# A change to a kernel

A Trainium2 kernel in Tile. Each change is traced through the code before it is run; then its result is given, and at the end why.

## The inputs

From the reference program:

~~~python
D_MODEL = 1024
BATCH = 1
SEQ = 512
DEPTH = 2
CTX_LEN = 256
GRID_W = 64
HEAD_DIM = 64
N_HEADS_A = 8
N_KV_A = 2
N_HEADS_B = 8
N_KV_B = 2
WINDOW = 128
BLOCK = 128
D_FF = -(-8 * D_MODEL // (3 * 256)) * 256
ROPE_THETA = 10000.0
NORM_EPS = 1e-6
NEG_INF = -1e30
Q_A = N_HEADS_A * HEAD_DIM
KV_A = N_KV_A * HEAD_DIM
Q_B = N_HEADS_B * HEAD_DIM
KV_B = N_KV_B * HEAD_DIM
IN_SIZES = (Q_A, KV_A, KV_A, Q_B, KV_B, KV_B, D_MODEL, D_MODEL)
IN_COLS = Q_A + 2 * KV_A + Q_B + 2 * KV_B + 2 * D_MODEL
kernel_name = "hybrid_dit_window_dense_gqa_prefix"
_drawn_inputs = setup_inputs
def setup_inputs(seed: int = 0) -> dict:
    key = jax.random.key(seed)
    ks = jax.random.split(key, 20)
    f32 = jnp.float32
    nrm = lambda k, shape, s: jax.random.normal(k, shape, f32) * s
    return {
        "x": nrm(ks[0], (BATCH, SEQ, D_MODEL), 1.0),
        "c": nrm(ks[1], (BATCH, D_MODEL), 1.0),
        "ctx": nrm(ks[2], (BATCH, CTX_LEN, D_MODEL), 1.0),
        "c_ctx": nrm(ks[3], (D_MODEL,), 1.0),
        "w_ada": nrm(ks[4], (DEPTH, D_MODEL, 6 * D_MODEL), 0.5 * D_MODEL ** -0.5),
        "b_ada": nrm(ks[5], (DEPTH, 6 * D_MODEL), 0.01),
        "norm1_g": 1.0 + nrm(ks[6], (DEPTH, D_MODEL), 0.02),
        "norm2_g": 1.0 + nrm(ks[7], (DEPTH, D_MODEL), 0.02),
        "w_in": nrm(ks[8], (DEPTH, D_MODEL, IN_COLS), D_MODEL ** -0.5),
        "q_norm_g": 1.0 + nrm(ks[9], (DEPTH, HEAD_DIM), 0.02),
        "k_norm_g": 1.0 + nrm(ks[10], (DEPTH, HEAD_DIM), 0.02),
        "sink_a": nrm(ks[11], (DEPTH, N_HEADS_A), 0.5),
        "w_proj_a": nrm(ks[12], (DEPTH, Q_A, D_MODEL), Q_A ** -0.5),
        "w_proj_b": nrm(ks[13], (DEPTH, Q_B, D_MODEL), Q_B ** -0.5),
        "w_out": nrm(ks[14], (DEPTH, D_MODEL, D_MODEL), D_MODEL ** -0.5),
        "w_ffn_gate": nrm(ks[15], (DEPTH, D_MODEL, D_FF), D_MODEL ** -0.5),
        "w_ffn_up": nrm(ks[16], (DEPTH, D_MODEL, D_FF), D_MODEL ** -0.5),
        "w_ffn_down": nrm(ks[17], (DEPTH, D_FF, D_MODEL), D_FF ** -0.5),
        "final_norm_g": 1.0 + nrm(ks[18], (D_MODEL,), 0.02),
    }
def setup_inputs(seed=0):
    import zlib
    import numpy as np
    out = dict(_drawn_inputs(seed))
    spreads = {}
    factors = {'ctx': 3.101,
     'b_ada': 4.69,
     'norm1_g': 8.0,
     'norm2_g': 6.491,
     'q_norm_g': 8.0,
     'k_norm_g': 8.0,
     'sink_a': 8.0,
     'final_norm_g': 2.905}
    for name, (base, spread) in spreads.items():
        noise = np.random.default_rng([zlib.crc32(name.encode()), seed]).standard_normal(out[name].shape)
        drawn = base * np.exp(spread * noise) if base else spread * noise
        out[name] = __import__('jax').numpy.asarray(drawn.astype(out[name].dtype))
    for name, factor in factors.items():
        out[name] = (out[name] * factor).astype(out[name].dtype)
    return out
~~~

## The kernel

This version passes the check below. Parts that the changes do not touch are left out, as marked.

~~~python
from collections import deque
from contextlib import ExitStack
import numpy as np
import concourse.bacc as bacc
import concourse.bass as bass
import concourse.tile as tile
from concourse import mybir
from concourse.bass_utils import run_bass_kernel_spmd
from concourse.masks import make_identity
F32 = mybir.dt.float32
F32R = mybir.dt.float32r
BF16 = mybir.dt.bfloat16
AF = mybir.ActivationFunctionType
ALU = mybir.AluOpType
AX = mybir.AxisListType
P = 128
D = 1024
KD = D // P
SEQ = 512
CTX = 256
TOK = SEQ + CTX
DEPTH = 2
HD = 64
GRID_W = 64
DFF = 2816
NF = DFF // P
GROUPS = ((0, 7), (7, 7), (14, 8))
UNITS = 34
ADA_RATE = 0.35
FAST = (True, True)
PLAIN = 2
ROPE_LATER = ((0.0, 9.0, 12.0, 5.0), (0.0, 0.0, 0.0, 6.0))
AHEAD = 7
SLOTS = 5
EPS = 1e-6
BIG = 1e30
SCALE = HD ** -0.5
C_QA, C_KA, C_VA, C_QB, C_KB, C_VB, C_GA, C_GB = 0, 512, 640, 768, 1280, 1408, 1536, 2560
SHUF = [(i + 16) % 32 for i in range(32)]
class Weights:
    def __init__(self, nc, pool, ahead):
        self.nc, self.pool, self.ahead = nc, pool, ahead
        self.todo = []
        self.raw = {}
        self.done = {}
        self.at = 0
        self.aux = None
    def add(self, ap):
        self.todo.append(ap)
    def load(self, i):
        if i < len(self.todo) and i not in self.raw and i not in self.done:
            ap = self.todo[i]
            n = ap.shape[1]
            t = self.pool.tile([P, 1024], F32, name=f"wf{i}", tag="wf", bufs=3)
            self.nc.sync.dma_start(out=t[:, :n], in_=ap)
            self.raw[i] = (t, n)
    def split(self, i, engine=None, tiles=None):
# ... lines 58 to 63 left out
        high = lambda: self.nc.scalar.activation(hi[:, :n], t[:, :n], AF.Copy)
        low = lambda: (engine or (self.nc.vector if self.aux is None else self.nc.gpsimd)).tensor_tensor(lo[:, :n], t[:, :n], hi[:, :n], ALU.subtract)
# ... lines 66 to 89 left out
        up = es.enter_context(tc.tile_pool(name="up", bufs=UNITS))
        wp = es.enter_context(tc.tile_pool(name="wp", bufs=3))
        sp = es.enter_context(tc.tile_pool(name="sp", bufs=4))
        psS = es.enter_context(tc.tile_pool(name="psS", bufs=2, space=bass.MemoryType.PSUM))
# ... lines 94 to 97 left out
def drain(gen):
    for _ in gen:
        pass
class Kernel:
    def __init__(self, tc, nc, a, cst, up, wp, sp, psS, psM):
        self.tc, self.nc, self.a = tc, nc, a
        self.cst, self.up, self.wp, self.sp, self.psS, self.psM = cst, up, wp, sp, psS, psM
# ... lines 105 to 109 left out
        self.rate = 1
# ... lines 111 to 114 left out
    def unit(self, s, dt=F32):
        return self.up.tile([P, TOK], dt, name=self.nm(s), tag="u")
# ... lines 117 to 121 left out
        return self.psS.tile([P, 1024], F32, name=self.nm(s), tag="s")
    def small(self, s, shape, bufs=4, dt=F32):
# ... lines 124 to 129 left out
            self.late.pop(0)[2]()
    def defer(self, us, fn):
        self.n += 1
        self.late.append((self.clock + us, self.n, fn))
        self.late.sort(key=lambda t: t[:2])
    def flush(self):
        while self.late:
            self.late.pop(0)[2]()
    def background(self, n=None):
        for _ in range(self.rate if n is None else n):
            for dot in self.bgload:
                dot()
            self.bgload = self.bg.popleft()() if self.bg else ()
    def split(self, src, hi, lo):
        self.nc.scalar.activation(hi, src, AF.Copy)
        self.nc.vector.tensor_tensor(lo, src, hi, ALU.subtract)
    def weight_order(self, l):
        a, W = self.a, self.W
        idx = {m: i for i, m in enumerate([0, 1, 2, 3, 4, 6, 7, 8, 9, 10] + list(range(12, 28)))}
        win = lambda m: W.add(a["w_in"][l, idx[m]])
        for m in (4, 0, 1, 2):
            win(m)
        for m in range(2):
            W.add(a["w_v"][l, m])
        for m in (3, *range(12, 20), 10, 6, 7, 8, 9, *range(20, 28)):
            win(m)
        for m in range(8):
            W.add(a["w_proj"][l, m])
        for _ in range(2):
            for m in range(8):
                W.add(a["w_out"][l, m])
        if FAST[l]:
            for f in range(2 * PLAIN):
                W.add(a["w_gu"][l, f])
        for g, (f0, fn) in enumerate(GROUPS):
            for f in range(2 * f0, 2 * (f0 + fn)):
                if not FAST[l]:
                    W.add(a["w_gu"][l, f])
            for _ in range(2 if g == len(GROUPS) - 1 else 1):
                for m in range(8):
                    W.add(a[f"w_dn{g}"][l, m])
    def run(self):
        nc, a = self.nc, self.a
        self.xg = self.tc.dram_tile([16, P, TOK], F32, name="gate_scratch")
        self.xs = self.tc.dram_tile([KD, P, TOK], F32, name="x_scratch")
# ... lines 175 to 179 left out
        self.xt = [self.unit("x") for _ in range(KD)]
# ... lines 181 to 209 left out
    def first(self, tiles, fourth):
# ... lines 211 to 232 left out
        def prep(i, low=nc.vector):
            hi, lo = (v.rearrange("p (a b) -> p a b", a=2) for v in prep_tiles())
            t = raw.pop(i)
            nc.scalar.activation(hi, t, AF.Copy)
# ... lines 237 to 262 left out
        def finish(half, j):
# ... lines 264 to 269 left out
            for s in range(2):
                m = self.mod[0][s][:, f:f + 4]
                nc.vector.tensor_tensor(m, cv[:, :, s], self.bada[:, 0, f:f + 4], ALU.add)
                if j == 1:
                    nc.vector.scalar_tensor_tensor(m, m, 1.0, self.cols[:, 0, 0, 4 * half:4 * half + 4], ALU.add, ALU.mult)
# ... lines 275 to 303 left out
        rb = self.unit("rbs")
# ... lines 305 to 313 left out
        times, affine, high, low = self.norm_steps(0, 0, 0, TOK, rb)
# ... lines 315 to 319 left out
        times(0)
# ... lines 321 to 326 left out
        times(1)
# ... lines 328 to 332 left out
        for i, (w, (chunks, evac)) in enumerate(zip(ws, tiles)):
            wide = self.wide("d") if i == 2 else None
            for c, (c0, c1) in enumerate(chunks):
# ... lines 336 to 346 left out
        times(2)
# ... lines 348 to 356 left out
        times(3, nc.gpsimd)
# ... lines 358 to 365 left out
        times(4, nc.gpsimd)
        times(5)
        finish(1, 0)
        affine(4)
        times(6)
        high(4)
        low(4)
        times(7)
# ... lines 374 to 378 left out
        self.W.split(3, tiles=prep_tiles())
# ... lines 380 to 386 left out
        for c in fourth[0]:
            drain(self.job(w, c, fourth[1]))
# ... lines 389 to 391 left out
    def ada(self, l, f, both):
# ... lines 393 to 395 left out
        def dot(s):
            junk = self.wp.tile([P, 1024], BF16, name=self.nm("junk"), tag="junk", bufs=1)
            acc = self.small("acc", [P, 1])
            nc.vector.scalar_tensor_tensor(junk, t, 1.0, self.crow[:, s, :], ALU.mult, ALU.mult, accum_out=acc)
            nc.vector.tensor_tensor(self.mod[l][s][:, f:f + 1], acc, self.bada[:, l, f:f + 1], ALU.add)
        return [lambda s=s: dot(s) for s in range(2 if both else 1)]
    def ada_scale(self, l, j, s):
        c = self.mod[l][s][:, (1 + 3 * j) * KD:(2 + 3 * j) * KD]
        self.nc.vector.scalar_tensor_tensor(c, c, 1.0, self.cols[:, l, j, :], ALU.add, ALU.mult)
    def square(self, k, c0, c1, eng=None):
        nc = self.nc
        x = self.xt[k][:, c0:c1]
        if k == 0:
            self.sq = None
            if c0 == 0:
                self.ssq = self.unit("ssq")
            nc.scalar.activation(self.ssq[:, c0:c1], x, AF.Square)
        else:
            t = self.unit("sq")
# ... lines 415 to 418 left out
            (eng or nc.gpsimd).tensor_tensor(self.ssq[:, c0:c1], self.ssq[:, c0:c1], t[:, c0:c1], ALU.add)
    def rstd_cols(self, ps, n, width, out):
        nc = self.nc
        v = self.small("rv", [P, 12])
        nc.scalar.activation(v[:, :n], ps, AF.Identity, bias=self.eps, scale=1.0 / width)
        nc.gpsimd.tensor_tensor(out, v[:, :n], self.mhalf[:, :n], ALU.pow)
    def stats(self, c0, c1):
# ... lines 426 to 428 left out
        for t in range(nt):
            parts = [self.ssq] + ([self.sq] if self.sq else [])
            for i, q in enumerate(parts):
# ... lines 432 to 440 left out
    def norm_steps(self, l, j, c0, c1, rb):
# ... lines 442 to 446 left out
        def times(i, eng=nc.vector):
            t[i] = self.unit("t")
            eng.tensor_tensor(t[i][:, c0:c1], xt[i][:, c0:c1], rb[:, :c1 - c0], ALU.mult)
        def affine(i, eng=nc.gpsimd):
            for s, (t0, t1) in enumerate(((0, SEQ), (SEQ, TOK))):
                b0, b1 = max(c0, t0), min(c1, t1)
                if b1 > b0:
                    x = t[i][:, b0:b1]
                    scale, shift = (self.mod[l][s][:, k * KD + i:k * KD + i + 1] for k in (1 + 3 * j, 3 * j))
                    if eng is nc.scalar:
                        eng.activation(x, x, AF.Identity, bias=shift, scale=scale)
                    else:
                        eng.tensor_scalar(x, x, scale, shift, ALU.mult, ALU.add)
        def high(i):
            if c0 == 0:
                hh[i], hl[i] = self.unit("hh", F32R), self.unit("hl", F32R)
            nc.scalar.activation(hh[i][:, c0:c1], t[i][:, c0:c1], AF.Copy)
        def low(i):
            nc.vector.tensor_tensor(hl[i][:, c0:c1], t[i][:, c0:c1], hh[i][:, c0:c1], ALU.subtract)
        return times, affine, high, low
    def norm(self, l, j, c0, c1, pace):
        def one():
            r = self.stats(c0, c1)
            self.defer(2.0, lambda: two(r))
        def two(r):
            times, affine, high, low = self.norm_steps(l, j, c0, c1, self.spread(r, c0, c1))
            def step(i):
                if i < KD:
                    times(i)
                    affine(i)
                if 1 <= i <= KD:
                    high(i - 1)
                if i >= 2:
                    low(i - 2)
            for i in range(KD + 2):
                self.defer(0.4 + pace * i, lambda i=i: step(i))
        self.defer(2.2, one)
# ... lines 484 to 496 left out
    def job(self, w, chunk, evac, xs=None, pre=None):
# ... lines 498 to 503 left out
        for k, (a, i, b) in enumerate(xs):
            us = self.mm3(ps, w, (a[i], b[i]), k, c0, c1, k == 0, k == len(xs) - 1)
            self.pe(us)
            yield us
        if pre:
            pre()
        evac(ps, c0, c1)
    def dense(self, chunks, evac, xs=None):
        w = self.weight()
        for c in chunks:
            yield from self.job(w, c, evac, xs)
    def dense_first(self, tiles):
        ws = [self.weight(2 - i) for i in range(3)]
        for i in range(max(len(c) for c, _ in tiles)):
            if i:
                self.flush()
            jobs = [self.job(w, chunks[i], evac, pre=self.W.prepare if i else None) for w, (chunks, evac) in zip(ws, tiles) if i < len(chunks)]
            if i:
                for _ in range(6):
                    for job in jobs[:2]:
                        yield next(job)
# ... lines 525 to 536 stand in the diff
            self.nc.tensor.matmul(st[:, 2 * t:2 * t + 2], sq[:, t * P:(t + 1) * P], self.blk, start=True, stop=True)
        self.rstd_cols(st[:, :2 * (n // P)], 2 * (n // P), HD, r)
    def q_tile(self, l, mx, m, n):
        nc = self.nc
        x = self.unit("q")
        self.Q[mx][m] = x
        sq = self.unit("qsq") if mx else None
        nt = n // P
        def evac(ps, c0, c1):
            if mx:
                nc.scalar.activation(sq[:, c0:c1], ps, AF.Square)
                nc.scalar.activation(x[:, c0:c1], ps, AF.Copy, scale=self.qkg[:, l, 0:1])
            else:
                nc.scalar.activation(x[:, c0:c1], ps, AF.Copy, scale=-SCALE)
            if c1 < n:
                return
# ... lines 553 to 562 stand in the diff
            self.defer(3.0, scale)
        def scale():
            r = self.rq[:, m, :nt, :]
            nc.vector.tensor_scalar(r, r, SCALE, None, ALU.mult)
            nc.vector.tensor_scalar(self.nrq[:, m, :nt, :], r, -1.0, None, ALU.mult)
        return evac
    def k_tile(self, l, mx):
        nc = self.nc
        x = self.unit("k")
        sq = self.unit("ksq") if mx else None
        def evac(ps, c0, c1):
            if mx:
                nc.scalar.activation(sq[:, c0:c1], ps, AF.Square)
                nc.scalar.activation(x[:, c0:c1], ps, AF.Copy, scale=self.qkg[:, l, 1:2])
            else:
                nc.scalar.activation(x[:, c0:c1], ps, AF.Copy)
            if c1 == TOK:
                if mx:
                    self.defer(1.5, stat)
                else:
                    self.rope(x)
                    self.defer(6.0, done)
        def stat():
            r = self.small("rk", [P, 12])
            self.head_stats(sq, TOK, r)
            self.defer(3.0, lambda: widen(r))
        def widen(r):
            rx = self.unit("rkx")
            nc.vector.tensor_copy(rx.rearrange("p (a d) -> p a d", d=64), r.unsqueeze(2).to_broadcast([P, 12, 64]))
            self.defer(1.6, lambda: scale(rx))
        def scale(rx):
# ... lines 594 to 597 left out
            nc.vector.tensor_tensor(x, x, rb[:, :TOK], ALU.mult)
            self.rope(x)
            self.defer(5.0, done)
        def done():
            self.K[mx] = [(self.unit("kh", F32R), self.unit("kl", F32R)) for _ in range(2)]
            for half in range(2):
                for g in range(2):
# ... lines 605 to 607 left out
                    if half == 0:
                        nc.scalar.activation(hi[r0:r0 + 64], src, AF.Copy)
                        nc.vector.tensor_tensor(lo[r0:r0 + 64], src, hi[r0:r0 + 64], ALU.subtract)
                    else:
                        nc.scalar.activation(hi[r1:r1 + 64], src, AF.Copy)
                        nc.vector.tensor_copy(lo[r1:r1 + 64], lo[r0:r0 + 64])
        return evac
    def v_tiles(self):
        nc = self.nc
        w = [self.weight(2), self.weight(1)]
        self.V = self.vp.tile([P, TOK // P, 4, P], F32R, name=self.nm("v"), tag="v")
        for t in range(TOK // P):
            ps = self.bank("v")
            ts = slice(t * P, (t + 1) * P)
            for k in range(KD):
                wh, wl = w[k // 4]
                ks = slice((k % 4) * 256, (k % 4 + 1) * 256)
                nc.tensor.matmul(ps[:, :256], self.hh[k][:, ts], wl[:, ks], start=(k == 0), stop=False)
                nc.tensor.matmul(ps[:, :256], self.hl[k][:, ts], wh[:, ks], start=False, stop=False)
                nc.tensor.matmul(ps[:, :256], self.hh[k][:, ts], wh[:, ks], start=False, stop=(k == KD - 1))
                self.pe(3 * pe_us(256))
                yield
            self.split(ps[:, :256].rearrange("p (g d) -> p g d", g=4), self.V[:, t, :, 0:64], self.V[:, t, :, 64:128])
# ... lines 631 to 635 left out
    def att_queries(self, u):
# ... lines 637 to 640 left out
        for i in range(2):
            h0, l0 = (0, 64) if i == 0 else (64, 0)
            c = slice(i * P, (i + 1) * P)
            nc.scalar.activation(st[h0:h0 + 64, c], q[h0:h0 + 64], AF.Copy)
            nc.gpsimd.tensor_tensor(st[l0:l0 + 64, c], q[h0:h0 + 64], st[h0:h0 + 64, c], ALU.subtract)
    def att_scores(self, u, i):
# ... lines 647 to 663 left out
        if mx == 0:
# ... lines 665 to 674 left out
                mk = self.mask[:, 3 * P:]
            nc.vector.tensor_tensor_reduce(sv, sv, mk, 1.0, self.nsink[:, c:c + 1], ALU.add, ALU.min, ngm)
        else:
            mxc = self.small("mx", [P, 1], 4)
            nc.vector.tensor_reduce(mxc, s, AX.X, ALU.max)
            nc.vector.tensor_scalar(ngm, mxc, self.nrq[:, hp, n, i:i + 1], None, ALU.mult)
        u[i] = (s, ngm)
    def att_exp(self, u, i):
        nc = self.nc
        l, mx, n, hp = u["l"], u["mx"], u["n"], u["hp"]
        s, ngm = u[i]
        if i == 0:
            u["den"] = self.small("den", [P, 2, 2], 4)
        den = u["den"]
        pt = u["p", i] = self.unit("p")
        sc = self.rq[:, hp, n, i:i + 1] if mx else -1.0
        nc.scalar.activation(pt[:, :len(u["kt"]) * P], s, AF.Exp, bias=ngm, scale=sc, accum_out=den[:, 0, i:i + 1])
# ... lines 692 to 698 stand in the diff
        if u["mx"] == 0:
            nc.vector.tensor_tensor(den[:, 0, :], den[:, 0, :], den[:, 1, :], ALU.add)
# ... lines 701 to 710 stand in the diff
            u["pt"] = [self.pp.tile([P, 6, 256], F32R, name=self.nm("pt"), tag="pt", bufs=4) for _ in range(2)]
        j0 = 2 * c
        jn = min(2, len(u["kt"]) - j0)
        if jn <= 0:
            return None
        ps = self.bank("pt")
        for j in range(jn):
            for i in range(2):
                o = (2 * j + i) * P
                nc.tensor.transpose(ps[:, o:o + P], u["p", i][:, (j0 + j) * P:(j0 + j + 1) * P], self.ident)
        dst = [t[:, j0:j0 + jn, :].rearrange("p a b -> p (a b)") for t in u["pt"]]
        return ps[:, :jn * 256], dst
    def att_values(self, u):
        nc = self.nc
        mx, hp, kt = u["mx"], u["hp"], u["kt"]
        av = u["av"] = self.bank("av")
        for j, t in enumerate(kt):
            v = self.V[:, t, 2 * mx + hp // 2, :]
            for x in range(2):
                nc.tensor.matmul(av[:, :256], v, u["pt"][x][:, j, :], start=(j == 0 and x == 0), stop=(j == len(kt) - 1 and x == 1))
    def att_bottom(self, u):
        u["bot"] = self.tp.tile([64, 256], F32, name=self.nm("bot"), tag="bot", bufs=2)
        self.nc.scalar.activation(u["bot"], u["av"][64:128, :256], AF.Copy)
    def att_sum(self, u):
        n = u["n"]
        y = self.Q[u["mx"]][u["hp"]]
        for i in range(2):
            c = slice(i * P, (i + 1) * P)
            self.nc.vector.tensor_tensor(y[i * 64:(i + 1) * 64, n * P:(n + 1) * P], u["av"][0:64, c], u["bot"][:, c], ALU.add)
    def attention(self, units, tail=()):
        nc = self.nc
        N = len(units)
        at = lambda i: units[i] if 0 <= i < N else None
        aux = []
        credit = 0.0
        for i in range(N + 4):
            credit += ADA_RATE
            a, t, v, y = at(i), at(i - 2), at(i - 3), at(i - 4)
            def high(r):
                if r:
                    nc.scalar.activation(r[1][0], r[0], AF.Copy)
            def low(r):
                if r:
                    nc.vector.tensor_tensor(r[1][1], r[0], r[1][0], ALU.subtract)
            b = at(i - 1)
            if y:
                self.att_sum(y)
            if b:
                self.att_exp(b, 1)
# ... lines 760 to 766 stand in the diff
            low(r)
            yield i
            r = self.att_transpose(t, 1) if t else None
            high(r)
            if self.W.aux:
                aux = list(self.W.aux.popleft())
            elif credit >= 1:
                credit -= 1
                aux = list(self.bgload)
                self.bgload = self.bg.popleft()() if self.bg else ()
            if aux:
                aux.pop(0)()
            if i >= N:
                cut = 0 if i == N else 2 if i < N + 3 else 3
                now, tail = tail[:cut], tail[cut:]
                for act, _ in now:
                    act()
# ... lines 784 to 799 left out
            if i >= N:
# ... lines 801 to 804 left out
    def load_gates(self, m, n):
        if m < 8:
            self.gate[m] = [self.unit("ga"), self.unit("gb")]
# ... lines 808 to 814 left out
    def branch(self, Y, b, i):
        y = self.Q[b][i]
        Y[b][i] = []
        def act():
            hi, lo = self.unit("yh", F32R), self.unit("yl", F32R)
            Y[b][i] += [hi, lo]
            self.nc.scalar.activation(hi[:, :self.n_tok], y[:, :self.n_tok], AF.Copy)
# ... lines 822 to 827 left out
    def mix(self, units, fill, us, share, rest=0.0, tail=()):
        N = len(units)
        at = lambda i: units[i] if 0 <= i < N else None
        size, work = [], []
        for i in range(N + 4):
# ... lines 833 to 843 left out
        rate = (us + sum(work)) / sum(size)
        due = 0.0
        self.W.aux = deque()
        for i in self.attention(units, tail):
            due += max(rate * size[i] - work[i], 0.0) / 5
# ... lines 849 to 857 left out
    def gates(self, base, n, chunks):
        nc = self.nc
        for m in range(8):
            t = self.unit("g")
            def evac(ps, c0, c1, t=t, m=m):
                nc.scalar.activation(t[:, c0:c1], ps, AF.Copy)
                if c1 == n:
                    nc.scalar.dma_start(out=self.xg[base + m][:, :n], in_=t[:, :n])
            yield from self.dense(chunks, evac)
    def load_tables(self):
        for t, src in ((self.cos, "cos"), (self.sin, "sin"), (self.mask, "mask")):
            self.nc.sync.dma_start(out=t, in_=self.a[src])
    def layer(self, l):
        with self.tc.tile_pool(name="tp", bufs=1, reuse_waits="tile") as self.tp:
            self.cos, self.sin, self.mask = (self.tp.tile([P, n], F32, name=self.nm(s), tag=s) for s, n in (("cos", SEQ), ("sin", SEQ), ("mask", 5 * P)))
# ... lines 873 to 875 left out
            self.cos = self.sin = self.mask = None
        self.rest(l, Y)
    def mixers(self, l):
        nc, tc = self.nc, self.tc
        last = l == DEPTH - 1
        n = SEQ if last else TOK
        nb = n // P
        chunks = [(0, 512)] if last else [(0, 384), (384, 768)]
        halves = [(0, 256), (256, 512)] if last else chunks
        kchunks = [(0, 384), (384, 768)]
        streams = ((0, 0, SEQ), (1, SEQ, n))
        gus = 64 * 3 * sum(pe_us(c1 - c0) for c0, c1 in chunks)
        self.Q = [[None] * 4, [None] * 4]
        self.K = [None, None]
        start = [(kchunks, self.k_tile(l, 0)), (halves, self.q_tile(l, 0, 0, n)), (halves, self.q_tile(l, 0, 1, n))]
        if l == 0:
            with tc.tile_pool(name="ap", bufs=3) as self.ap:
                self.first(start, (chunks, self.q_tile(l, 0, 2, n)))
            nc.sync.dma_start(out=self.crow, in_=self.a["crow"].to_broadcast([P, 2, D]))
            nc.scalar.activation(self.crow, self.crow, AF.Silu)
            nc.vector.tensor_scalar(self.nsink, self.sink, -1.0, None, ALU.mult)
            for f in list(range(16, 24)) + list(range(32, 40)) + list(range(24, 32)):
                self.bg.append(lambda f=f: self.ada(l, f, not last))
        else:
            drain(self.dense_first(start))
            drain(self.dense(chunks, self.q_tile(l, 0, 2, n)))
        self.xt = None
        with tc.tile_pool(name="vp", bufs=1) as self.vp, tc.tile_pool(name="pp", bufs=4) as self.pp:
            self.rate = 1
            self.rate = 0
            drain(self.v_tiles())
            self.rate = 1
            units = self.units_of(l, 0, nb)
            for u in units[:2]:
                self.att_queries(u)
            drain(self.dense(chunks, self.q_tile(l, 0, 3, n)))
            nc.scalar.activation(self.small("warm", [P, 1], 1), self.eps, AF.Exp)
            self.rate = 0
            fill = self.gates(0, n, chunks)
            self.mix(units, fill, gus, 0.6)
            drain(fill)
            self.rate = 1
            self.K[0] = None
            self.rq = self.small("rq", [P, 4, 6, 2], 1)
            self.nrq = self.small("nrq", [P, 4, 6, 2], 1)
            drain(self.dense(kchunks, self.k_tile(l, 1)))
            units = self.units_of(l, 1, nb)
            for m in range(4):
                if m == 3:
                    for u in units[:2]:
                        self.att_queries(u)
                drain(self.dense(chunks, self.q_tile(l, 1, m, n)))
            self.rate = 0
            fill = self.gates(8, n, chunks)
            Y = [[None] * 4, [None] * 4]
            self.n_tok = n
            self.gate = {}
            self.mix(units, fill, gus, 0.4, 5.0, [self.branch(Y, b, i) for b in range(2) for i in range(4)][:7])
            self.load_gates(0, n)
            for step in self.branch(Y, 1, 3):
                step()
            self.sigmoid(0, n)
            drain(fill)
            self.hh = self.hl = self.Q = self.V = None
        return Y
    def rest(self, l, Y):
# ... lines 942 to 944 left out
        n = SEQ if last else TOK
        chunks = [(0, 512)] if last else [(0, 384), (384, 768)]
        halves = [(0, 256), (256, 512)] if last else chunks
        streams = ((0, 0, SEQ), (1, SEQ, n))
        with ExitStack() as es:
# ... lines 950 to 956 left out
            if not fast:
                self.feed(l, last, n, chunks, halves, streams)
        if fast:
            with tc.tile_pool(name="xa", bufs=1, reuse_waits="tile") as self.xa:
                self.gate_up(l, last, n, tq)
            with tc.tile_pool(name="xp", bufs=1, reuse_waits="tile") as self.xp:
                self.down(l, last, n, chunks, halves, streams)
    def merge(self, n, halves, Y):
# ... lines 965 to 967 left out
        for m in range(8):
            self.load_gates(m + 1, n)
            self.rate = int(m > 0)
            wh, wl = self.weight()
            hi, lo = self.unit("mh", F32R), self.extra("ml", F32R)
            g = gate[m]
            for h, (c0, c1) in enumerate(halves):
                cs = slice(c0, c1)
                for b in range(2):
# ... lines 977 to 979 left out
                    nc.vector.tensor_tensor(g[b][:, cs], g[b][:, cs], ps, ALU.mult)
                nc.gpsimd.tensor_tensor(g[0][:, cs], g[0][:, cs], g[1][:, cs], ALU.add)
                if h == 0:
                    self.sigmoid(m + 1, n)
                self.defer(1.2, lambda g=g, hi=hi, lo=lo, cs=cs: self.split(g[0][:, cs], hi[:, cs], lo[:, cs]))
# ... lines 985 to 987 left out
    def residual(self, l, streams, ps, x, c0, c1, gate):
        for s, t0, t1 in streams:
            b0, b1 = max(c0, t0), min(c1, t1)
            if b1 > b0:
                self.nc.vector.scalar_tensor_tensor(x[:, b0:b1], ps[:, b0 - c0:b1 - c0], self.mod[l][s][:, gate:gate + 1],
                                                    x[:, b0:b1], ALU.mult, ALU.add)
    def project(self, l, last, n, halves, streams, mt):
        nc = self.nc
        self.xt = []
        def load_x(m):
            if m < 8:
                x = self.unit("x")
# ... lines 1000 to 1004 left out
        for i, c in enumerate(halves):
            for m in range(8):
                if i == 0:
                    load_x(m + 2)
                def evac(ps, c0, c1, m=m):
                    self.residual(l, streams, ps, self.xt[m], c0, c1, 16 + m)
                    self.defer(0.2, lambda: self.square(m, c0, c1))
                drain(self.dense([c], evac, mt))
# ... lines 1013 to 1021 left out
        self.rate = 0
# ... lines 1023 to 1025 left out
    def feed(self, l, last, n, chunks, halves, streams):
# ... lines 1027 to 1029 left out
        for g, (f0, fn) in enumerate(GROUPS):
            act, tiles = [], []
            for f in range(fn):
                s = self.unit("s")
                hi, lo = self.unit("ah", F32R), self.extra("al", F32R)
                def ev_gate(ps, c0, c1, s=s):
                    nc.scalar.activation(s[:, c0:c1], ps, AF.Silu)
                def ev_up(ps, c0, c1, s=s, hi=hi, lo=lo):
                    nc.vector.tensor_tensor(s[:, c0:c1], s[:, c0:c1], ps, ALU.mult)
                    self.split(s[:, c0:c1], hi[:, c0:c1], lo[:, c0:c1])
                if g == 0 and f < 2:
                    tiles += [(halves, ev_gate), (halves, ev_up)]
                    if f == 1:
                        drain(self.dense_first(tiles[:3]))
                        self.rate = 1
                        drain(self.dense(*tiles[3]))
                else:
                    drain(self.dense(chunks, ev_gate))
                    drain(self.dense(chunks, ev_up))
                act.append((hi, lo))
            self.down_group(l, last, chunks, halves, streams, g == len(GROUPS) - 1, act)
        if last:
            self.flush()
    def down_group(self, l, last, chunks, halves, streams, end, act, step=lambda m: None):
        nc = self.nc
        if end and not last:
# ... lines 1056 to 1059 left out
        for i, c in enumerate(halves if end else [chunks]):
            for m in range(8):
                def evac(ps, c0, c1, m=m):
                    self.residual(l, streams, ps, self.xt[m], c0, c1, 40 + m)
                    if end:
                        self.defer(0.2, lambda: self.square(m, c0, c1))
                        if i and not last:
                            x = self.xt[m]
                            self.defer(3.0, lambda: nc.scalar.dma_start(out=self.xs[m][:, :SEQ], in_=x[:, :SEQ]))
                step(m)
                drain(self.dense([c] if end else c, evac, act))
            if end:
# ... lines 1072 to 1075 left out
    def high(self, op, j, x, hw):
        self.H[op][j] = self.up.tile([P, TOK], F32R, name=self.nm("H"), tag="u")
        self.nc.scalar.activation(self.H[op][j][:, :hw], x, AF.Copy)
    def low(self, op, j, x, hw, eng=None):
        (eng or self.nc.vector).tensor_tensor(self.H[op][j][:, hw:2 * hw], x, self.H[op][j][:, :hw], ALU.subtract)
    def modulated(self, l, i, t, c0, c1, eng):
        for s, (t0, t1) in enumerate(((0, SEQ), (SEQ, TOK))):
            b0, b1 = max(c0, t0), min(c1, t1)
            if b1 > b0:
                x = t[:, b0 - c0:b1 - c0]
                scale, shift = (self.mod[l][s][:, k * KD + i:k * KD + i + 1] for k in (4, 3))
                if eng is self.nc.scalar:
                    eng.activation(x, x, AF.Identity, bias=shift, scale=scale)
                else:
                    eng.tensor_scalar(x, x, scale, shift, ALU.mult, ALU.add)
    def norm_half(self, l, n, c0, c1):
# ... lines 1092 to 1094 left out
        t = self.t0 = [None] * KD
        def one():
            r = self.stats(c0, c1)
            self.defer(2.0, lambda: two(r))
        def two(r):
            rb = self.spread(r, c0, c1)
            def step(i):
                if i < KD:
                    t[i] = self.tq.tile([P, hw], F32, name=self.nm("t"), tag="t", bufs=15)
                    nc.vector.tensor_tensor(t[i], self.xt[i][:, c0:c1], rb[:, :hw], ALU.mult)
                    self.modulated(l, i, t[i], c0, c1, nc.gpsimd)
                if 1 <= i <= KD:
                    self.high("21" if i > 4 else "11", (i - 1) % 4, t[i - 1], hw)
                if i >= 2:
                    self.low("21" if i > 5 else "11", (i - 2) % 4, t[i - 2], hw)
            for i in range(KD + 2):
                self.defer(0.4 + 2.0 * i, lambda i=i: step(i))
        self.defer(2.2, one)
    def gate_up(self, l, last, n, tq):
        nc = self.nc
        hw = n // 2
        H, xt, t0 = self.H, self.xt, self.t0
        lo_, hi_ = slice(0, hw), slice(hw, 2 * hw)
# ... lines 1118 to 1120 left out
        def prod(ps, w, off, op, first):
            wh, wl = w
            for j in range(4):
                ks = slice(off + j * P, off + (j + 1) * P)
                x = H[op][j]
                for i, (a, b) in enumerate(((wl, x[:, lo_]), (wh, x[:, hi_]), (wh, x[:, lo_]))):
# ... lines 1127 to 1138 left out
        def split_high(src, dst):
            nc.scalar.activation(dst[0], src, AF.Copy)
# ... lines 1141 to 1148 left out
        def prep_g(f):
            if f < NF:
                S[f]["A1"] = op2(self.wp, 1024, "w", 3)
                self.split(S[f]["G"], *S[f]["A1"])
        def prep_s(f):
            if f < NF:
                s = S[f]["S"] = self.xa.tile([P, 1024], F32, name=self.nm("S"), tag="S", bufs=1)
                G, U = S[f]["G"], S[f]["U"]
                nc.vector.scalar_tensor_tensor(s[:, :512], U[:, :512], -1.0, U[:, 512:], ALU.mult, ALU.subtract)
                nc.vector.tensor_tensor(s[:, 512:], G[:, :512], U[:, :512], ALU.add)
        def prep_s2(f):
            if f < NF:
                G, s = S[f]["G"], S[f]["S"]
                nc.gpsimd.tensor_tensor(G[:, :512], G[:, :512], s[:, :512], ALU.subtract)
                nc.gpsimd.tensor_tensor(G[:, 512:], G[:, 512:], G[:, :512], ALU.add)
        def prep_13(f):
            if f < NF:
                new_13(f)
                self.split(S[f]["S"], *S[f]["S13"])
# ... lines 1168 to 1192 left out
        def ev_s1(f):
            S[f]["s"] = self.unit("s")
            nc.scalar.activation(S[f]["s"][:, lo_], S[f]["a"], AF.Copy)
        def ev_c11(f):
            s = S[f]["s"][:, lo_]
            nc.vector.tensor_tensor(s, S[f]["b"], s, ALU.add)
        def ev_sum(f, cs):
            if cs is lo_:
                S[f]["t"] = self.unit("t")
            nc.scalar.activation(S[f]["t"][:, cs], S[f]["a"], AF.Copy)
# ... lines 1203 to 1205 left out
        def silu1(f):
            s = S[f]["s"][:, lo_]
            nc.scalar.activation(s, s, AF.Silu)
        def ev_c12(f):
            nc.scalar.activation(S[f]["s"][:, hi_], S[f]["a"], AF.Silu)
        def ev_act(f):
            s = S[f]["s"][:, :n]
            nc.vector.tensor_tensor(s, s, S[f]["t"][:, :n], ALU.mult)
# ... lines 1214 to 1217 left out
        t, tt = [None] * KD, []
        def plain(i, half, ws, ps=None):
            ps = self.bank("d")[:, :hw]
            for k in range(KD):
# ... lines 1222 to 1224 left out
                nc.tensor.matmul(ps, wl[:, ks], x[:, lo_], start=k == 0, stop=False)
                nc.tensor.matmul(ps, wh[:, ks], x[:, hi_], start=False, stop=False)
                nc.tensor.matmul(ps, wh[:, ks], x[:, lo_], start=False, stop=k == KD - 1)
# ... lines 1228 to 1230 left out
            cs = hi_ if half else lo_
            if i % 2 == 0:
                if not half:
                    S[f]["s"] = self.unit("s")
                evs.append(lambda: nc.scalar.activation(S[f]["s"][:, cs], ps, AF.Silu))
            else:
                evs.append(lambda: nc.vector.tensor_tensor(S[f]["s"][:, cs], S[f]["s"][:, cs], ps, ALU.mult))
        evs = deque()
        def times(i, eng):
            t[i] = (self.tq.tile([P, hw], F32, name=self.nm("t"), tag="t", bufs=15) if i < KD - 1 else self.unit("t"))[:, :hw]
            nc.vector.tensor_tensor(t[i], xt[i][:, c0:c1], rb[:, :hw], ALU.mult)
            self.modulated(l, i, t[i], c0, c1, eng)
# ... lines 1243 to 1250 left out
        load_g(PLAIN)
        load_u(PLAIN)
        load_u(PLAIN + 1)
        self.flush()
        r = self.stats(c0, c1)
        drain(g)
# ... lines 1257 to 1259 left out
        for k in range(KD + 2):
            if k < KD:
                times(k, (nc.gpsimd, nc.scalar)[k % 2])
            if 1 <= k <= KD:
                self.high("12" if k <= 4 else "22", (k - 1) % 4, t[k - 1], hw)
            if k >= 2:
                self.low("12" if k < 6 else "22", (k - 2) % 4, t[k - 2], hw)
            if k == 2:
                drain(g)
            if k == 5:
                evs.popleft()()
                drain(plain(2, 0, w[2]))
                new_13(PLAIN)
                self.W.split(self.W.at, tiles=S[PLAIN]["S13"])
            if k == 9:
                evs.popleft()()
        jobs = [plain(i, 1, w[i]) for i in range(2)]
        for k in range(KD + 1):
            for g in jobs:
                next(g, None)
        drain(plain(2, 1, w[2]))
        for j in J:
            nc.vector.tensor_tensor(t[j], t[j], t[j + 4], ALU.subtract)
            nc.vector.tensor_tensor(t0[j], t[j], t0[j], ALU.subtract)
            if j % 2 == 0:
                u = self.unit("t1")
                tt.extend((u[:, lo_], u[:, hi_]))
            nc.vector.tensor_tensor(tt[j], t0[j], t[j + 4], ALU.add)
            self.high("T2", j, t0[j], hw)
            if j:
                self.low("T2", j - 1, t0[j - 1], hw)
        self.low("T2", 3, t0[3], hw)
        for i in range(KD):
            spill(i)
        evs.popleft()()
        evs.popleft()()
        store(0)
        load_g(PLAIN + 1)
        prep_s(PLAIN)
        prep_g(PLAIN)
        prep_s2(PLAIN)
        for j in J:
            nc.vector.tensor_tensor(t0[j + 4], t0[j + 4], t0[j], ALU.add)
            self.high("T3", j, t[j], hw)
            self.low("T3", j, t[j], hw)
        evs.popleft()()
        w3 = self.W.get(-1)
        drain(plain(3, 0, w3))
        for j in J:
            self.high("T1", j, tt[j], hw)
            self.low("T1", j, tt[j], hw)
        evs.popleft()()
        drain(plain(3, 1, w3))
        w = w3 = None
        H["12"] = None
        p1(PLAIN)
        prep_24(PLAIN)
        prep_13(PLAIN)
        evs.popleft()()
        store(1)
        ev_s1(PLAIN)
        p2(PLAIN)
        for j in J:
            self.high("T4", j, t0[j + 4], hw)
            self.low("T4", j, t0[j + 4], hw)
        ev_c11(PLAIN)
        load_g(PLAIN + 2)
        tq.close()
        with self.tc.tile_pool(name="pa", bufs=1, side="right", reuse_waits="tile") as pa:
            raw = {}
            def prefetch(i):
                raw[i] = pa.tile([P, TOK], F32, name=self.nm("ar"), tag="ar", bufs=SLOTS)
                nc.sync.dma_start(out=raw[i][:, :n], in_=self.acts[i][:, :n])
            def act(i):
                hi, lo = self.unit("ah", F32R), self.unit("al", F32R)
                self.split(raw[i][:, :n], hi[:, :n], lo[:, :n])
                self.act.append((hi, lo))
            self.act = []
            for f in range(PLAIN, NF):
                end = f == NF - 1
                nf = f + 1
                bg = not last and PLAIN + 2 <= f and not end
                q6(f)
                if end:
                    act(0)
                    prefetch(SLOTS)
                prep_s(nf)
                if f > PLAIN:
                    silu1(f)
                    ev_diff(f - 1, lo_)
                prep_g(nf)
                prep_s2(nf)
                r7(f)
                ev_sum(f, lo_)
                if f > PLAIN:
# ... lines 1355 to 1358 left out
                if end:
# ... lines 1360 to 1367 left out
                ev_sum(f, hi_)
                ev_diff(f, hi_)
                prep_13(nf)
                if end:
# ... lines 1372 to 1379 left out
                if end:
# ... lines 1381 to 1390 left out
                if f > PLAIN:
# ... lines 1392 to 1394 left out
            for i in range(4, AHEAD):
                act(i)
                if i == 5:
                    ev_diff(NF - 1, lo_)
# ... lines 1399 to 1401 left out
        self.rate = 0
    def down(self, l, last, n, chunks, halves, streams):
# ... lines 1404 to 1409 left out
        def ready(f):
            if f < NF:
                hi = self.unit("ah", F32R)
                lo = self.unit("al", F32R) if f < GROUPS[0][1] else self.xp.tile([P, TOK], F32R, name=self.nm("al"), tag="x", bufs=18)
# ... lines 1414 to 1418 left out
        def load_x():
            m = len(self.xt)
            if m < 8:
                x = self.unit("x")
# ... lines 1423 to 1429 left out
        self.rate = int(not last)
        for g, (f0, fn) in enumerate(GROUPS):
            act, self.act = self.act[:fn], []
            def step(m):
                load_x()
                f = f0 + fn + m
                if g + 1 < len(GROUPS) and m < GROUPS[g + 1][1]:
                    load(f + 2)
                    ready(f)
                if not last and m % 2:
                    self.defer(2.2, lambda: self.background(1))
            self.down_group(l, last, chunks, halves, streams, g == len(GROUPS) - 1, act, step)
        self.rate = 0
        if last:
            self.flush()
    def final(self, c0, c1, end):
        nc = self.nc
        n = c1 - c0
        tiles = [(k0, kn, self.unit("o")[:, :kn * n].rearrange("p (k t) -> p k t", k=kn)) for k0, kn in ((0, 1), (1, 2), (3, 3), (6, 2))]
        def one():
            r = self.stats(c0, c1)
            if end:
                k0, kn, o = tiles[2]
                for k in range(kn):
                    nc.scalar.activation(o[:, k, :], self.xt[k0 + k][:, c0:c1], AF.Copy, scale=self.fcol[:, k0 + k:k0 + k + 1])
            self.defer(3.0, lambda: two(r))
        def two(r):
            rb = self.spread(r, c0, c1)
            if end:
                rs = self.unit("rbs")
                nc.scalar.activation(rs[:, :n], rb[:, :n], AF.Copy)
            def group(i):
                k0, kn, o = tiles[i]
                for k in range(kn):
                    if end and i == 2:
                        nc.gpsimd.tensor_tensor(o[:, k, :], o[:, k, :], rs[:, :n], ALU.mult)
                    else:
                        nc.vector.scalar_tensor_tensor(o[:, k, :], self.xt[k0 + k][:, c0:c1], self.fcol[:, k0 + k:k0 + k + 1], rb[:, :n], ALU.mult, ALU.mult)
                (nc.sync if i % 2 else nc.scalar).dma_start(out=self.a["out"][k0:k0 + kn, :, c0:c1].rearrange("k p t -> p k t"), in_=o)
            for i in range(len(tiles)):
                self.defer(2.5 * i, lambda i=i: group(i))
        self.defer(2.2, one)
def _rope_tables():
    rows = SEQ // GRID_W
# ... lines 1474 to 1478 left out
    c, s = np.cos(ang), np.sin(ang)
# ... lines 1480 to 1486 left out
def kernel(x, c, ctx, c_ctx, w_ada, b_ada, norm1_g, norm2_g, w_in, q_norm_g, k_norm_g, sink_a,
# ... lines 1488 to 1493 left out
    cos, sin = _rope_tables()
# ... lines 1495 to 1501 left out
    arrays = {
# ... lines 1503 to 1512 left out
        "cos": cos, "sin": sin, "mask": mask,
# ... lines 1514 to 1520 left out
    for g, (f0, fn) in enumerate(GROUPS):
# ... lines 1522 to 1525 left out
    aps["out"] = nc.dram_tensor("out", (KD, P, SEQ), F32, kind="ExternalOutput").ap()
# ... lines 1527 to 1532 left out
    return np.ascontiguousarray(out.reshape(D, SEQ).T).reshape(1, SEQ, D)
~~~

## The check

Each version is built for the chip and then run in the instruction-level simulator with its race detector on. The run must end, and the outputs must be finite and agree with the reference within bounds. A version can fail by a data race, a semaphore race, a deadlock, NaN or inf, wrong values, a read of memory that it has not written, or a refusal by the build. The simulator fills memory that was never written with NaN and refuses most reads of bytes that still belong to an earlier tile. Tile gives a tile its slot at its first write; tiles of one tag take their slots in the order in which the code first writes them, while other ready work may be reordered; a deadlock over slots is found when the kernel is built. The race detector takes semaphore waits and drains, with what follows from them, as order. Queue order serves between TensorE's matmuls and transposes, except in the row-tile case below; on another engine it does not order a compute instruction's write after an earlier compute instruction's read, whatever the distance. It also counts as data races, when nothing orders them, two engines on one PSUM bank and 32-partition quadrant, reads included; two matmuls from different row tiles of one tiling mode into one bank and quadrant; and two Pool instructions in which different Q7 cores both read or both write the same 16 partitions, the cores being counted from each operand's start partition. A wait on an engine's compute instruction covers its earlier compute instructions. Most reads of SBUF or PSUM bytes last written under another tensor's name are refused, padding included.

## Change 1, to the kernel above

~~~diff
--- before.py
+++ after.py
@@ -525,12 +525,23 @@
             for job in jobs:
                 yield from job
     def rope(self, x):
-        nc = self.nc
-        sw, t = self.unit("sw"), self.unit("rt")
-        nc.gpsimd.tensor_tensor(t[:, :SEQ], x[:, :SEQ], self.cos, ALU.mult)
-        nc.vector.stream_shuffle(sw[:, :SEQ], x[:, :SEQ], SHUF)
-        nc.vector.tensor_tensor(sw[:, :SEQ], sw[:, :SEQ], self.sin, ALU.mult)
-        nc.vector.tensor_tensor(x[:, :SEQ], t[:, :SEQ], sw[:, :SEQ], ALU.add)
+        for step in self.rope_steps(x):
+            step()
+    def rope_steps(self, x):
+        nc = self.nc
+        r = []
+        def shuffle():
+            r.extend((self.unit("sw"), self.unit("rt")))
+            sw, t = r
+            nc.gpsimd.tensor_tensor(t[:, :SEQ], x[:, :SEQ], self.cos, ALU.mult)
+            nc.vector.stream_shuffle(sw[:, :SEQ], x[:, :SEQ], SHUF)
+        def times():
+            sw = r[0]
+            nc.vector.tensor_tensor(sw[:, :SEQ], sw[:, :SEQ], self.sin, ALU.mult)
+        def add():
+            sw, t = r
+            nc.vector.tensor_tensor(x[:, :SEQ], t[:, :SEQ], sw[:, :SEQ], ALU.add)
+        return shuffle, times, add
     def head_stats(self, sq, n, r):
         st = self.bank("hst")
         for t in range(n // P):
@@ -553,10 +564,11 @@
             if mx:
                 self.defer(1.5, stat)
             put_off = ROPE_LATER[mx][m]
-            if put_off:
-                self.defer(put_off, lambda: self.rope(x))
-            else:
-                self.rope(x)
+            for i, step in enumerate(self.rope_steps(x)):
+                if put_off:
+                    self.defer(put_off + 1.5 * i, step)
+                else:
+                    step()
         def stat():
             r = self.rq[:, m, :nt, :]
             self.head_stats(sq, n, r.rearrange("p t h -> p (t h)"))
@@ -692,7 +704,7 @@
         if mx == 0:
             c = l * 8 + 2 * hp + i
             nc.scalar.activation(den[:, 1, i:i + 1], self.sink[:, c:c + 1], AF.Exp, bias=ngm)
-    def att_normalise(self, u, end=False):
+    def att_normalise(self, u):
         nc = self.nc
         den = u["den"]
         rec = self.small("rec", [P, 2], 4)
@@ -701,10 +713,7 @@
         nc.vector.reciprocal(rec, den[:, 0, :])
         for i in range(2):
             pt = u["p", i][:, :len(u["kt"]) * P]
-            if end and i == 0:
-                nc.scalar.activation(pt, pt, AF.Copy, scale=rec[:, i:i + 1])
-            else:
-                nc.gpsimd.tensor_scalar(pt, pt, rec[:, i:i + 1], 1.0, ALU.mult, ALU.mult)
+            nc.gpsimd.tensor_scalar(pt, pt, rec[:, i:i + 1], 1.0, ALU.mult, ALU.mult)
     def att_transpose(self, u, c):
         nc = self.nc
         if c == 0:
@@ -760,7 +769,7 @@
             if a:
                 self.att_scores(a, 0)
             if b:
-                self.att_normalise(b, i == N)
+                self.att_normalise(b)
             yield i
             r = self.att_transpose(t, 0) if t else None
             high(r)
~~~

### Trace

1. The diff, hunk by hunk.
 - `rope` now loops over `rope_steps(x)`. That function returns three closures, `shuffle, times, add`. They share a list `r` holding two `"u"` tag units, `sw` and `rt`.
 - `q_tile.evac`: the steps run at once, or are deferred at `put_off`, `put_off + 1.5` and `put_off + 3.0`.
 - `att_normalise` loses `end`. Both `pt` slices now go through `nc.gpsimd.tensor_scalar`, and the `nc.scalar.activation` branch disappears.
 - The call in `attention` drops `i == N`.

2. `rope` called directly. For `k_tile`, and for `q_tile` with put_off 0, the three closures run back to back. The instruction stream is Pool mult into `t`, Vector shuffle into `sw`, Vector mult by `sin`, Vector add into `x`. The old order was the same. `self.unit("sw"), self.unit("rt")` are still created in that order, and the first writes are still `t` then `sw`. Nothing differs.

3. Do the closures bind the right objects? `defer(put_off + 1.5 * i, step)` passes the function itself, so there is no late lookup of the loop variable. `r` is local to one `rope_steps` call, so two ropes in flight do not share it. `x` is a parameter, fixed per call. `times` reads `r[0]`, which exists only after `shuffle` ran. The late list is sorted on `(clock + us, n)`, so due times rise by 1.5 within one tile. `flush` pops from the front of the same sorted list, so the order also holds there. The `i` in `evac` is new and shadows nothing used there: `x`, `sq`, `m` and `mx` are among the captured names.

4. Is `rope_steps` entered once per tile? `if c1 < n: return` precedes it. With chunks (0,384),(384,768) and n=768 it is entered at the second chunk. With halves (0,256),(256,512) and n=512 it is entered at the second half, and with the single chunk (0,512) at that chunk. One entry each.

5. Who reads `x` between the delayed steps? `att_queries` reads `q`, and program order in the trace decides which version it sees. A query read emitted before `add` would take unrotated values. The due times of `add` are:
 - mx 0: m=1 at 9+3=12, m=2 at 12+3=15, m=3 at 5+3=8.
 - mx 1: m=3 at 6+3=9.

 For mx 0, m=1 and m=2, `v_tiles` follows the evacuations. It charges 6 × 8 × 3 = 144 matmuls of 256 columns. At the Trainium skill's warm TensorE rate of about N/2.4 ns that is about 15.4 us. The body of `pe_us` is left out, but this is its natural scale. Then `dense(chunks, q_tile(l,0,3,n))` adds 8 × 3 matmuls per chunk, at least 5 us. The total passes 15 before `mix` starts. Only `units[:2]` are queried before `q_tile` m=3, and those come after `v_tiles`. m=1 is due at 12 and was evacuated before m=2, so it is done. m=2 is due at 15 against about 15.4, and it is used by neither of the first two units if heads or blocks lead the order.

6. m=3 of both mixers. `units_of` is left out, so the order of units is not printed. With `hp` as the outer index, hp=3 is first queried after 18 units in layer 0, or 12 in layer 1. `mix` charges `gus` = 64 × 3 × `pe_us` over the chunks, about 61 us in layer 0 and 41 us in layer 1. By three quarters of that, far more than 9 us has passed. With blocks outermost, the fourth unit would need Q[.][3] very early, and the margin would be thin. The old 6.0 delay for mx 1 would already have been tight there. This remains a residual doubt, because the ordering line is left out.

7. The mx 1 tile m=3 also defers `stat` at 1.5 and `scale` at 4.5. `stat` reads `sq`, which was written from `ps`, not from `x`. `scale` touches `rq` and `nrq`. Interleaving these with `shuffle` at 6, `times` at 7.5 and `add` at 9 shares no bytes.

8. Are the tables alive? `self.cos` and `self.sin` are read inside the closures, late. They are set to None only after `mixers`. All ropes are due within 15 us of their evacuation, while `mix` for mx 1 plus `drain(fill)` still follow. The read therefore finds the tiles. `self.xt = None` and the close of `ap` touch nothing in these closures.

9. Slots of tag `"u"`, 34 of them. `sw` and `rt` now stay live across code that may first-write other units such as "g" and "p". The longest-lived set near m=3 is `hh`/`hl` 16, Q 4, K 4 = 24. Units "p" come two per attention unit over about three stages, giving about 30, plus "g" tiles and the pair, so the pool may be full. Can a blocked first write hold back the release of `sw`/`rt`? `times` reads `sw` and `sin`, and `add` reads `t` and `sw` and writes `x`. Neither first-writes a `"u"` tile, and neither depends on a tile first-written after `shuffle`. As ready work they may be scheduled past a blocked write, so the pair frees itself. The same holds if the m=1 and m=2 ropes overlap, which costs four slots: after `first`, 16 + 3 + 4 + 4 = 27. No cycle forms.

10. Orders among engines for the split rope. The Pool product `t` is read by Vector `add`, and `sw` passes shuffle → mult → add on Vector. The Trainium skill warns that a same-engine read-after-write on Vector needs a wait. All these are tile accesses whose dependencies Tile records with the real APs, so distance in the code alters nothing. The in-place `x[:, :SEQ]` write follows the Pool and Vector reads of `x` through the same tracking.

11. `att_normalise` at i == N. For unit N-1, half 0 now uses `nc.gpsimd.tensor_scalar(pt, pt, rec, 1.0, mult, mult)`. `pt` is a `unit("p")` in SBUF and `rec` is a `small` in SBUF written by `reciprocal`. Pool has no PSUM operand here, which the Trainium skill requires. The value is p·rec·1.0, equal to the removed activation's scale·p. Start partition 0 on all operands keeps each Q7 core on its own 16 partitions, and the two halves are different tiles. The later transposes read `u["p", i]` after this write by tile dependency. The removed ScalarE copy carried no manual wait.

12. Other uses of the `end` argument: the only printed call is changed together with the definition.

13. Weighing. The riskiest new access is the late `add` into a Q tile against `att_queries` on that tile. It closes by the 8 to 15 us due times against the `v_tiles` charge and the place of hp 3 in `mix`, apart from the unseen `units_of`. Slot pressure closes because `times` and `add` need no new slot. The Pool normalise is legal and equal in value. The forecast is a pass, with a small remainder for wrong values.

Verdict before the run: it passes the check (chance of passing: 90 in 100).

### Result

The version deadlocked.

~~~text
DeadlockException: Deadlock detected!
Tile wa_720_3638 (needed by I-3639, InstDMACopy from kernel.py::395) is waiting for a slot of tag 'wf' of pool 'wp' (bufs=3); all of that tag's slots are held by wa_656_3330, wf23_3410, wf24_3556.
Tile p_694_3523 (needed by I-3524, InstActivation from kernel.py::703) is waiting for a slot of tag 'u' of pool 'up' (bufs=34); all of that tag's slots are held by g_669_3407, hh_102_505, hh_105_531, hh_107_537, hh_109_543, hh_65_327, hh_80_382, hh_89_439, hh_97_469, hl_103_506, hl_106_532, hl_108_538, hl_110_544, hl_66_328, hl_81_383, hl_90_440, hl_98_470, kh_626_3174, kh_628_3176, kl_627_3175, kl_629_3177, p_675_3446, p_681_3479, p_689_3503, q_13_132, q_143_922, q_14_133, q_15_137, q_592_3007, q_614_3112, q_633_3214, q_650_3314, rt_687_3499, sw_686_3498.
Tile S_707_3580 (needed by I-3581, InstMatmult from kernel.py::669) is waiting for a slot of tag 's' of pool 'psS' (bufs=2); all of that tag's slots are held by S_690_3505, S_695_3525.
If the tiles on a line above must be live at the same time, raise bufs= for their tag or give some of them another tag.
  line 1536, in kernel: with tile.TileContext(nc) as tc:
~~~

## Trying a fix

The message counts 34 `u` tiles held: g 1, `hh`/`hl` 16, `kh`/`kl` 4, p 3, q 8, and the pair `sw_686`, `rt_687`. Step 9 counted Q as 4, but in mixer 1 both mixers' rows of `Q` live. Undivided, `rope` emits its `add` directly behind the shuffle, and the pair is freed before `p_694` asks. The change's `put_off + 1.5 * i` emits `add` later, likely behind Vector work that needs the blocked exp. `p_694` then finds no slot; its exp is the likely reader of `S_690`, so `S_707` waits too, with the transposes behind it that free older p tiles. A repair must end mixer 1's pair at once. Mixer 0 has four fewer q tiles and can keep the spacing, so only the delay changes.

~~~diff
--- before.py
+++ after.py
@@ -567,5 +567,5 @@
             for i, step in enumerate(self.rope_steps(x)):
                 if put_off:
-                    self.defer(put_off + 1.5 * i, step)
+                    self.defer(put_off + (0.0 if mx else 1.5 * i), step)
                 else:
                     step()
~~~

For mixer 1 the three steps fall due together at 6.0 and run in order of `self.n`, so the instructions stand as in the passing kernel and 32 tiles remain when `p_694` asks. Mixer 0 keeps the split: the same set there is 30 with the pair, and its layer 0 part is not in the message. What remains is layer 1's slots, the late `add` against queries in unprinted unit order, and the Pool normalise at the end, all small risks. Chance of passing: 86 in 100.

The patched version passed the check.

The run confirms that ending mixer 1's pair in one piece cures the deadlock; the patched version was not run on a chip. It gives up the 1.5 spacing in mixer 1, which affects `m == 3` alone. "A repair must end mixer 1's pair at once" is too strong: the message also names another tag for some of the tiles, though no run tried it. What held `add` back, and the transposes placed behind `S_707`, are guesses at left-out lines. The undivided `rope` does not emit its `add` directly behind the shuffle either, for the multiply by `sin` stands between them. The instructions stand as in the passing kernel for that rope alone, since the Pool normalise of the change stays.

## Why change 1 failed

The message gives half of the deciding rule: a first write waits while all slots of its tag are held. The other half, that work which needs no slot is not thereby sure to run, is inferred from `sw_686` and `rt_687`, which are still held. The first kernel had the same 6.0 delay, but it traced the whole rope in one piece, so only the multiply by `sin` stood between the pair's first writes and the `add` that releases it.

On a chip. The build stops while the instructions are being ordered, so no program exists and nothing reaches a chip.

The trace in hindsight. Step 9 went wrong. `self.Q = [[None] * 4, [None] * 4]` is cleared only at the end of `mixers`, and `branch` reads `self.Q[b][i]` for both `b`, so in mixer 1 the base is 28. The loop in `attention` likely gives four `p` tiles before the first transpose of `at(i - 2)`, and `gates` adds a `g`: 33, leaving one slot where a pair needs two.

The step noticed "the pool may be full" yet closed on "the pair frees itself". That ready work may be reordered does not promise that `times` and `add` pass a blocked write. The count of 27 for overlapping ropes concerned mixer 0, the easier place, where the patched version keeps the spacing and passes. Step 2 holds for the undivided calls, and step 7 rightly found no shared bytes, but it did not ask how long the slots are held. Step 13 carried the error of step 9 into the forecast with "Slot pressure closes because `times` and `add` need no new slot".

To carry over. When a helper with temporaries in a shared tag is split into deferred steps, add up every tile of that tag live at the point where the steps now fall, including results kept from an earlier phase. If the total exceeds `bufs`, do not rely on the scheduler to run the releasing step early.
